# A change to a kernel

A Trainium2 kernel in Tile. Each change is traced through the code before it is run; then its result is given, and at the end why.

## The inputs

From the reference program:

~~~python
D_MODEL = 1024
BATCH = 1
SEQ = 512
DEPTH = 1
N_RET_HEADS = 8
RET_HEAD_DIM = D_MODEL // N_RET_HEADS
RET_WIDTH = N_RET_HEADS * RET_HEAD_DIM
RET_CHUNK = 128
ROPE_BASE = 10000.0
CONV_WIDTH = D_MODEL
CONV_GROUPS = 8
CONV_K = 3
FFN_HIDDEN = -(-8 * D_MODEL // (3 * 256)) * 256
EPS = 1e-6
N_MOD = 6
IN_SPLITS = [RET_WIDTH, RET_WIDTH, RET_WIDTH, RET_WIDTH,
             CONV_WIDTH, CONV_WIDTH, CONV_WIDTH,
             D_MODEL, D_MODEL]
IN_COLS = sum(IN_SPLITS)
N_DIFF_HEADS = 4
DIFF_HEAD_DIM = 64
DIFF_V_DIM = 2 * DIFF_HEAD_DIM
DIFF_WIDTH = N_DIFF_HEADS * DIFF_V_DIM
N_MLSTM_HEADS = 4
MLSTM_QK_DIM = 64
MLSTM_V_DIM = 128
MLSTM_WIDTH = N_MLSTM_HEADS * MLSTM_V_DIM
MIX_WIDTH = DIFF_WIDTH + MLSTM_WIDTH
CONV_WIDTH_2 = 4
CHUNK = 64
Q_BLOCK = 128
D_FF = 4 * D_MODEL
ROPE_THETA = 10000.0
IN_WIDTH = sum(IN_SIZES)
IN_OFFSETS = tuple(int(o) for o in np.cumsum(IN_SIZES)[:-1])
CONV_CH = 2 * N_MLSTM_HEADS * MLSTM_QK_DIM
_drawn_inputs = setup_inputs
def setup_inputs(seed=0):
    out = dict(first_inputs(seed))
    for name, value in second_inputs(seed + 1).items():
        if name != "x":
            out[name + "_2"] = value
    return out
def setup_inputs(seed=0):
    import zlib
    import numpy as np
    out = dict(_drawn_inputs(seed))
    spreads = {}
    factors = {'norm_mix_g': 8.0,
     'norm_ffn_g': 64.0,
     'conv_b_2': 8.0,
     'b_igate_2': 64.0,
     'lambda_k2_2': 6.128,
     'ret_w_out': 3.312}
    for name, (base, spread) in spreads.items():
        noise = np.random.default_rng([zlib.crc32(name.encode()), seed]).standard_normal(out[name].shape)
        drawn = base * np.exp(spread * noise) if base else spread * noise
        out[name] = __import__('jax').numpy.asarray(drawn.astype(out[name].dtype))
    for name, factor in factors.items():
        out[name] = (out[name] * factor).astype(out[name].dtype)
    return out
~~~

## The kernel

This version passes the check below. Parts that the changes do not touch are left out, as marked.

~~~python
import math
from contextlib import ExitStack
import concourse.bass as bass
import concourse.tile as tile
from concourse import mybir
from concourse._compat import with_exitstack
F32 = mybir.dt.float32
F32R = mybir.dt.float32r
I32 = mybir.dt.int32
AF = mybir.ActivationFunctionType
ALU = mybir.AluOpType
AX = mybir.AxisListType
P = 128
S = 512
D = 1024
KT = 8
NCH = 4
EPS = 1e-6
FF1 = 2816
KF1 = FF1 // P
FF2 = 4096
KF2 = FF2 // P
F_SPLIT = 16
W0 = 7
U_SPLIT = 10
DL = dict(
    rp=9.0, ro=6.0, rz=7.0, n1=2.2, n2=1.6, f1=2.5, f2=3.0, f3=2.0, g1=5.0, g2=1.5, g3=15.0, mb=5.0, mp=7.0, mz=9.0,
    d1=4.0, d2=2.0, d3=5.0, d4=5.0, d5=6.0, h1=4.0, h2=2.0, lanes=2, pool=0,
)
BUFS = dict(a=50, b=16, r=4)
TAGS = {n: "b" for n in (
    "dm rp0 rp1 rp2 rq0 rq1 rq2 roc rz ry md0 md1 md2 mp0 mp1 mp2 msq mnz mnt de dsq dp0 dp1 dp2 doc dnz scA scB "
    "s2q s3q s4q saq sbq r3s").split()}
TAGS.update({n: "r" for n in "qa qs ka ks dqa dqs dka dks cc u t0 modt mu mt fs ut xsq".split()})
PBUFS = dict(ps=4, pb=4)
PTAGS = {n: "pb" for n in (
    "cs xt rs0 rs1 rs2 rot ro rzt s2s s3s s4s sas sbs rfb rab r2b r3b r4b gb gg ge gm mb ms0 ms1 ms2 mo0 mo1 mzt "
    "ds dt dot do dzt yb ya").split()}
LAM_INIT = 0.8 - 0.6 * math.exp(-0.3 * 0)
AW = 520
V_NMG, V_NFG, V_FNG, V_PRE, V_POST, V_MLP = 0, 8, 16, 24, 32, 40
V_CW = 48
V_ADB = 72
V_CW2 = 120
V_CB2 = 136
V_DN = 140
V_MN = 141
V_N = 145
R_LAM, R_BI, R_BF = 0, 256, 260
R_N = 264
M_SHM, M_SCM, M_GTM, M_SHF, M_SCF, M_GTF = 0, 8, 16, 24, 32, 40
ADA_ORDER = [s for k in range(KT) for s in (M_SHM + k, M_SCM + k)] + [M_GTM + k for k in range(KT)]
ADA_ORDER += [s for k in range(KT) for s in (M_SHF + k, M_SCF + k)] + [M_GTF + k for k in range(KT)]
def _units():
    u = [("w0", k, W0 * P) for k in range(KT)]
    n = 0
    def main(count):
        nonlocal n
        u.extend(("ws", n + i, 1024) for i in range(count))
        n += count
    main(18 + 4 * 8 - 1 + 8 * 4 + 8)
    main(2 * KF1 + KF1)
    main(4)
    u.extend(("wm", i, 1040) for i in range(4))
    main(8 + 4 + 4 + 8 + 32 + 32)
    return u, n
@with_exitstack
def two_blocks_kernel(ctx: ExitStack, tc: tile.TileContext, args: dict, out: bass.AP, taps=None):
    nc = tc.nc
    taps = taps or {}
    const = ctx.enter_context(tc.tile_pool(name="const", bufs=1))
    pr = ctx.enter_context(tc.tile_pool(name="raw", bufs=6))
    pw = ctx.enter_context(tc.tile_pool(name="w", bufs=4))
    pa = ctx.enter_context(tc.tile_pool(name="a", bufs=1))
    pt = ctx.enter_context(tc.tile_pool(name="t", bufs=2))
    pp = ctx.enter_context(tc.tile_pool(name="ps", bufs=4, space=bass.MemoryType.PSUM))
    def A(name, dt=F32, w=S, tag=None):
        tag = tag or TAGS.get(name, "a")
        return pa.tile([P, AW], dt, tag=tag, name=name, bufs=BUFS[tag])[:, 0:w]
    def AR(name, w=S, tag=None):
        tag = tag or TAGS.get(name, "a")
        return A(name + "h", F32R, w, tag), A(name + "l", F32R, w, tag)
    def PS(name, tag=None):
        tag = tag or PTAGS.get(name, "ps")
        return pp.tile([P, S], F32, tag=tag, name=name, bufs=PBUFS[tag])
    def tap(name, ap):
        if name in taps:
            nc.sync.dma_start(out=taps[name], in_=ap)
    clock = [0.0]
    tasks = []
    def cost(n, passes=1):
        clock[0] += passes * max(n / 2.4 + 2.5, 107.0) / 1000.0
    def spawn(gen, delay=0.0):
        tasks.append([clock[0] + delay, gen])
        return tasks[-1]
    def advance(t):
        try:
            t[0] = clock[0] + next(t[1])
        except StopIteration:
            tasks.remove(t)
    def tick():
        for t in tasks:
            if t[0] <= clock[0]:
                advance(t)
                return
    waiting = []
    def queue(gen):
        def run():
            yield from gen
            lanes[0] -= 1
            start()
        waiting.append(run())
        start()
    lanes = [0]
    def start():
        while waiting and lanes[0] < DL["lanes"]:
            lanes[0] += 1
            spawn(waiting.pop(0))
    def finish(*which):
        while True:
            left = [t for t in tasks if not which or t in which]
            if not left:
                return
            t = min(left, key=lambda t: t[0])
            clock[0] = max(clock[0], t[0])
            advance(t)
    def mm3(o, a, b, first, last):
        cost(b[0].free_size(), 3)
        nc.tensor.matmul(o, a[0], b[0], start=first, stop=False)
        nc.tensor.matmul(o, a[0], b[1], start=False, stop=False)
        nc.tensor.matmul(o, a[1], b[0], start=False, stop=last)
    def split_hi(dst, src, scale=None, bias=None):
        kw = {}
        if scale is not None:
            kw["scale"] = scale
        if bias is not None:
            kw["bias"] = bias
        nc.scalar.activation(out=dst[0], in_=src, func=AF.Identity if kw else AF.Copy, **kw)
    def split_lo(dst, src, scale=None, bias=None, eng=None):
        if scale is None and bias is None:
            (eng or nc.vector).tensor_tensor(out=dst[1], in0=src, in1=dst[0], op=ALU.subtract)
        else:
            assert scale is None or bias is None
            nc.vector.scalar_tensor_tensor(
                out=dst[1], in0=src, scalar=bias if scale is None else scale, in1=dst[0],
                op0=ALU.add if scale is None else ALU.mult, op1=ALU.subtract,
            )
    def split(dst, src, scale=None, bias=None):
        split_hi(dst, src, scale, bias)
        split_lo(dst, src, scale, bias)
    units, _ = _units()
    raws, parts = {}, {}
    state = {"raw": 0, "hi": 0, "lo": 0, "next": 0, "ahead": 0, "pool": 0}
    SPLIT_AHEAD = 3
    def emit_raw(upto):
        while state["raw"] < min(upto, len(units)):
            i = state["raw"]
            name, idx, w = units[i]
            raws[i] = pr.tile([P, 1040], F32, tag="raw", name="raw")[:, 0:w]
            nc.sync.dma_start(out=raws[i], in_=args[name][idx])
            state["raw"] += 1
    def emit_hi(upto):
        while state["hi"] < min(upto, len(units)):
            i = state["hi"]
            emit_raw(i + 1)
            w = units[i][2]
            hi = pw.tile([P, 1040], F32R, tag="wh", name="wh")[:, 0:w]
            lo = pw.tile([P, 1040], F32R, tag="wl", name="wl")[:, 0:w]
            parts[i] = (hi, lo)
            split_hi(parts[i], raws[i])
            state["hi"] += 1
    def emit_lo(upto):
        while state["lo"] < min(upto, len(units)):
            i = state["lo"]
            emit_hi(i + 1)
            pool = state["pool"] and i % state["pool"] == 0
            split_lo(parts[i], raws.pop(i), eng=nc.gpsimd if pool else nc.vector)
            state["lo"] += 1
    def wnext(a, b, held=0):
        n = state["next"]
        state["next"] += 1
        ahead = state["ahead"]
        emit_hi(n + 1 + max(ahead - held, 0))
        emit_lo(n + max(ahead - max(held, 1) + 1, 1))
        hi, lo = parts.pop(n)
        return hi.rearrange("p (a b) -> p a b", a=a), lo.rearrange("p (a b) -> p a b", a=a)
    def proj_fm(o, act):
        h, l = wnext(KT, P)
        for k in range(KT):
            mm3(o, (h[:, k, :], l[:, k, :]), act[k], k == 0, k == KT - 1)
            tick()
    crow = pr.tile([P, 1040], F32, tag="raw", name="crow")[0:1, 0:D]
    nc.sync.dma_start(out=crow, in_=args["c"])
    vec = const.tile([P, V_N], F32, name="vec")
    nc.sync.dma_start(out=vec, in_=args["vec"])
    ident = const.tile([P, P], F32, name="ident")
    nc.sync.dma_start(out=ident, in_=args["ident"])
    ones = const.tile([P, P], F32, name="ones")
    nc.gpsimd.memset(ones, 1.0)
    mhalf = const.tile([P, 16], F32, name="mhalf")
    nc.gpsimd.memset(mhalf, -0.5)
    halfpi = const.tile([P, 1], F32, name="halfpi")
    nc.gpsimd.memset(halfpi, math.pi / 2)
    mod = const.tile([P, 48], F32, name="mod")
    gm = const.tile([P, 48], F32, name="gm")
    def small(name, w, dt=F32):
        return pt.tile([P, 8], dt, tag=name, name=name)[:, 0:w]
    def rstd(name, ssum, w, n=D):
        v = small(name + "v", w)
        nc.vector.tensor_scalar(out=v, in0=ssum, scalar1=1.0 / n, scalar2=EPS, op0=ALU.mult, op1=ALU.add)
        r = small(name + "r", w)
        nc.gpsimd.tensor_tensor(out=r, in0=v, in1=mhalf[:, 0:w], op=ALU.pow)
        return r
    ALL = slice(0, S)
    HALF = (slice(0, 256), slice(256, 512))
    class SumSq:
        def __init__(self, name, eng):
            self.name, self.eng, self.acc, self.last = name, eng, None, None
        def add(self, m, src, sl=ALL, scale=None):
            kw = {} if scale is None else {"scale": scale}
            q = {0: self.acc, KT - 1: self.last}.get(m)
            if q is None:
                q = A(self.name + "q")
                if m == 0:
                    self.acc = q
                elif m == KT - 1:
                    self.last = q
            nc.scalar.activation(out=q[:, sl], in_=src, func=AF.Square, **kw)
            if 0 < m < KT - 1:
                self.eng.tensor_tensor(out=self.acc[:, sl], in0=self.acc[:, sl], in1=q[:, sl], op=ALU.add)
        def done(self, chunks=range(NCH)):
            ps = PS(self.name + "s")
            for i, j in enumerate(chunks):
                c = slice(j * P, (j + 1) * P)
                nc.tensor.matmul(ps[:, i : i + 1], self.acc[:, c], ones[:, 0:1], start=True, stop=False)
                nc.tensor.matmul(ps[:, i : i + 1], self.last[:, c], ones[:, 0:1], start=False, stop=True)
                cost(1, 4)
            return ps[:, 0 : len(chunks)]
    def bcast_ps(name, r, n=NCH):
        ps = PS(name + "b")
        for j in range(n):
            nc.tensor.matmul(ps[:, j * P : (j + 1) * P], r[:, j : j + 1].to_broadcast([P, P]), ident, start=True, stop=True)
            cost(P, 2)
        return ps[:, 0 : n * P]
    def bcast(name, r):
        b = A(name + "b")
        nc.scalar.activation(out=b, in_=bcast_ps(name, r), func=AF.Copy)
        return b
    nc.scalar.activation(out=crow, in_=crow, func=AF.Silu)
    onesr = const.tile([1, P], F32R, name="onesr")
    nc.scalar.activation(out=onesr, in_=ones[0:1, :], func=AF.Copy)
    crs = [(A("ch", F32R)[0:1], A("cl", F32R)[0:1]) for _ in range(2)]
    cs = pr.tile([P, 1040], F32, tag="raw", name="cs")[:, 0:D]
    for j in range(2):
        split(crs[j], crow[:, j * S : (j + 1) * S])
        ps = PS("cs")
        for i in range(2):
            nc.tensor.matmul(ps, onesr, crs[j][i], start=i == 0, stop=i == 1)
        nc.scalar.activation(out=cs[:, j * S : (j + 1) * S], in_=ps, func=AF.Copy)
    ada_state = {"n": 0}
    def ada(count):
        for _ in range(count):
# ... lines 263 to 266 left out
            t = pr.tile([P, 1040], F32, tag="raw", name="adaw")[:, 0:D]
# ... lines 268 to 284 left out
    def part(t, sl):
        return tuple(x[:, sl] for x in t)
    ada(2)
    xtm = [[A("xtm"), A("xtm")] for j in range(NCH)]
# ... lines 289 to 291 left out
    def lagged(n, first, second, lag=2):
        for i in range(n + lag):
            if i < n:
                first(i)
            if i >= lag:
                second(i - lag)
    xsq = A("xsq")
    xr_ = [None] * NCH
    def chunk_rstd(j):
        s2 = small("xs2", 2)
        for g in range(2):
            nc.scalar.activation(out=xsq, in_=xtm[j][g], func=AF.Square, accum_out=s2[:, g : g + 1])
        s1 = small("xs1", 1)
        nc.vector.tensor_tensor(out=s1, in0=s2[:, 0:1], in1=s2[:, 1:2], op=ALU.add)
        xr_[j] = rstd("r1", s1, 1)
    def chunk_scale(j):
        for g in range(2):
            nc.vector.tensor_scalar(out=xtm[j][g], in0=xtm[j][g], scalar1=xr_[j], scalar2=None, op0=ALU.mult)
    def x_transposed(k):
        xt = PS("xt")
        for j in range(NCH):
            nc.tensor.transpose(xt[:, j * P : (j + 1) * P], xtm[j][k // 4][:, (k % 4) * P : (k % 4 + 1) * P], ident)
        return xt
    acc0 = [PS("acc", "ps" if i < 4 else "pb") for i in range(W0)]
    h = [AR("h") for k in range(KT)]
    with tc.manual_schedule(engines={mybir.EngineType.DVE, mybir.EngineType.Activation, mybir.EngineType.Pool}):
        lagged(NCH, chunk_rstd, chunk_scale, 1)
        xt = x_transposed(0)
        for k in range(KT):
# ... lines 321 to 329 left out
            for i in range(W0):
                mm3(acc0[i], (wh[:, i, :], wl[:, i, :]), h[k], k == 0, k == KT - 1)
                if i == 3 and k + 1 < KT:
                    xt = x_transposed(k + 1)
            if k + 1 < KT:
                ada(2)
    del xtm
    state["ahead"] = SPLIT_AHEAD
    freq = const.tile([P, 1], F32, name="freq")
    nc.sync.dma_start(out=freq, in_=args["freq"])
    posi = A("posi", I32)
    nc.sync.dma_start(out=posi, in_=args["pos"].broadcast_to([P, S]))
    rowv = const.tile([P, R_N], F32, name="rowv")
    nc.sync.dma_start(out=rowv, in_=args["rowv"].broadcast_to([P, R_N]))
    cv = []
    def conv_out(m, c_ps, u_ps, b_ps):
# ... lines 346 to 355 left out
        nc.vector.tensor_tensor(out=t0, in0=b_ps, in1=t0, op=ALU.mult)
        cv.append(t0)
    for m in range(2):
        conv_out(m, *acc0[3 * m : 3 * m + 3])
    sg0 = A("sg0")
    nc.scalar.activation(out=sg0, in_=acc0[6], func=AF.Silu)
    for m in range(2, KT):
        ps = []
        for i in range(3):
            p_ = PS("cvp")
            proj_fm(p_, h)
            ps.append(p_)
            ada(1)
        conv_out(m, *ps)
    posf = A("posf")
    nc.vector.tensor_copy(posf, posi)
# ... lines 372 to 389 left out
    def rope_pair(name, src, cos, sin, blk):
        a = A(name + "a")
        nc.vector.tensor_tensor(out=a, in0=src, in1=cos, op=ALU.mult)
        sw = A(name + "s")
        for p0 in range(0, P, 2 * blk):
            nc.scalar.activation(out=sw[p0 : p0 + blk], in_=src[p0 + blk : p0 + 2 * blk], func=AF.Copy)
            nc.scalar.activation(out=sw[p0 + blk : p0 + 2 * blk], in_=src[p0 : p0 + blk], func=AF.Copy)
        nc.vector.tensor_tensor(out=sw, in0=sw, in1=sin, op=ALU.mult)
        nc.vector.tensor_tensor(out=a, in0=a, in1=sw, op=ALU.add)
        o = AR(name)
        split(o, a)
        return o
    def proj_tm(act, e, n=256):
        w = [wnext(4, n, i) for i in range(2)]
        for j in range(NCH):
            for k in range(KT):
                wh, wl = w[k // 4]
                a = tuple(t[:, j * P : (j + 1) * P] for t in act[k])
                mm3(e[j], a, (wh[:, k % 4, :], wl[:, k % 4, :]), k == 0, k == KT - 1)
                if k % 2:
                    tick()
    yret = [None] * KT
    def scores_t(name, q, k):
        b0, b1, b2 = PS(name + "0"), PS(name + "1"), PS(name + "2")
        view = {0: b0, 1: b1[:, 0:384], 3: b1[:, 384:512], 2: b2[:, 0:256]}
        for n in (0, 1, 3, 2):
            kc = tuple(t[:, n * P : (n + 1) * P] for t in k)
            qc = tuple(t[:, n * P : S] for t in q)
            mm3(view[n], kc, qc, True, True)
        return view
    def transposed(name, z):
        zt = PS(name)
        for i in range(NCH):
            nc.tensor.transpose(zt[:, i * P : (i + 1) * P], z[:, i * P : (i + 1) * P], ident)
            cost(P)
        return zt
    def retention(hd, q, k, v, sg):
        dm = A("dm")
        nc.sync.dma_start(out=dm, in_=args["dmask"][:, hd, :])
        sc = scores_t("rs", q, k)
        t0, t1, t2 = A("rp0"), A("rp1"), A("rp2", w=256)
        tv = {0: t0, 1: t1[:, 0:384], 3: t1[:, 384:512], 2: t2}
        p0, p1, p2 = AR("rq0"), AR("rq1"), AR("rq2", w=256)
        for n, dst, src in ((0, p0, t0), (1, None, None), (3, p1, t1), (2, p2, t2)):
            nc.vector.tensor_tensor(out=tv[n], in0=sc[n], in1=dm[:, 0 : S - n * P], op=ALU.mult)
            if dst is not None:
                split(dst, src)
        pv = {0: p0, 1: tuple(t[:, 0:384] for t in p1), 3: tuple(t[:, 384:512] for t in p1), 2: p2}
        yield DL["rp"]
        ot = PS("rot")
        for n in range(NCH):
            mm3(ot[:, n * P : S], v[n], pv[n], n == 0, n == NCH - 1)
        oc = A("roc")
        nc.scalar.activation(out=oc, in_=ot, func=AF.Copy)
        yield DL["ro"]
        o = transposed("ro", oc)
        st = pt.tile([P, NCH, 6], F32, tag="st", name="st")
        mv = pt.tile([P, NCH, 2], F32, tag="mv", name="mv")
# ... lines 448 to 452 left out
        for i in range(NCH):
# ... lines 454 to 456 left out
            )
        yield DL["rz"]
        zt = transposed("rzt", z)
        y = A("ry")
# ... lines 461 to 463 left out
    def v_out(e2):
        vt = []
        for b in e2:
            t = AR("v")
            split(t, b)
            vt.append(t)
        return [
            [tuple(t[:, (n % 2) * 256 + hd * P : (n % 2) * 256 + (hd + 1) * P] for t in vt[n // 2]) for n in range(NCH)]
            for hd in range(2)
        ]
    v = None
    state["pool"] = DL["pool"]
    for hd in range(8):
        qk = []
        for nm in ("q", "k"):
            p_ = PS("qk")
            proj_fm(p_, h)
            qk.append(rope_pair(nm, p_, cos1, sin1, 64))
            ada(1)
        if hd % 2 == 0:
# ... lines 484 to 486 left out
        if hd:
            p_ = PS("gr")
            proj_fm(p_, h)
            sg = A("sg")
            nc.scalar.activation(out=sg, in_=p_, func=AF.Silu)
# ... lines 492 to 496 left out
    def merge_b(m):
        t = []
        for _ in range(2):
            p_ = PS("g")
            proj_fm(p_, h)
            s_ = A("sgm")
            nc.scalar.activation(out=s_, in_=p_, func=AF.Sigmoid)
            t.append(s_)
        yb = PS("yb")
        proj_fm(yb, cv)
        nc.vector.tensor_tensor(out=t[1], in0=yb, in1=t[1], op=ALU.mult)
        gates[m] = t
    def merge_a(m):
        ya = PS("ya")
        proj_fm(ya, yret)
        t = gates.pop(m)
        nc.vector.tensor_tensor(out=t[0], in0=ya, in1=t[0], op=ALU.mult)
        nc.vector.tensor_tensor(out=t[0], in0=t[0], in1=t[1], op=ALU.add)
        merged[m] = AR("mg", tag="b" if 2 * m + 2 <= BUFS["b"] - 2 else "a")
        split(merged[m], t[0])
    state["pool"] = 0
    for m in range(KT):
        t = AR("cv")
# ... lines 520 to 522 left out
    merge_b(1)
    finish()
    ada(48)
    for m in range(2, KT):
# ... lines 527 to 530 left out
    def halves_last(acts, lastk, n_m, evac, ssq, chain):
        w = [wnext(KT, P, i) for i in range(2)]
        for hf in range(2):
            b = PS("hl")
            for i in range(2):
                o = b[:, i * 256 : (i + 1) * 256]
                for n, k in enumerate(lastk):
                    mm3(o, (w[i][0][:, k, :], w[i][1][:, k, :]), part(acts[k], HALF[hf]), n == 0, n == KT - 1)
                    tick()
                evac(6 + i, o, HALF[hf])
            spawn(chain(hf))
    def norm_chain(name, ssq, then):
        def chain(hf):
            yield DL["n1"]
            s_ = ssq.done(range(2 * hf, 2 * hf + 2))
            r = rstd(name, s_, 2)
            yield DL["n2"]
            then(hf, bcast_ps(name, r, 2), r)
        return chain
    def first_tiles(outs, acts):
        w = [wnext(KT, P, i) for i in range(len(outs))]
        for hf in range(2):
            while tasks and len(tasks) > 1 - hf:
                finish(tasks[0])
            for k in range(KT):
                for o, (wh, wl) in zip(outs, w):
                    mm3(o[:, HALF[hf]], (wh[:, k, :], wl[:, k, :]), part(acts[k], HALF[hf]), k == 0, k == KT - 1)
                tick()
    ss = SumSq("s2", nc.gpsimd)
    x1 = []
    for m in range(KT):
        xr = A("xr")
        nc.sync.dma_start(out=xr, in_=args["xT"][:, m, :])
        x1.append(xr)
    def mix_evac(m, p_, sl):
        nc.vector.scalar_tensor_tensor(
            out=x1[m][:, sl], in0=p_, scalar=mod[:, M_GTM + m : M_GTM + m + 1], in1=x1[m][:, sl],
            op0=ALU.mult, op1=ALU.add,
        )
        ss.add(m, x1[m][:, sl], sl)
    for m in range(KT - 2):
        p_ = PS("mo")
        proj_fm(p_, merged)
        mix_evac(m, p_, ALL)
    h = [AR("h2") for _ in range(KT)]
# ... lines 576 to 578 left out
        def scaled(k):
            t[k] = A("modt", w=256)
            nc.vector.scalar_tensor_tensor(
                out=t[k], in0=x1[k][:, sl], scalar=gm[:, M_SCF + k : M_SCF + k + 1], in1=rb, op0=ALU.mult, op1=ALU.mult
            )
            split_hi(part(h[k], sl), t[k], bias=mod[:, M_SHF + k : M_SHF + k + 1])
        def low(k):
            split_lo(part(h[k], sl), t[k], bias=mod[:, M_SHF + k : M_SHF + k + 1])
            t[k] = None
# ... lines 588 to 591 left out
    def ftag(i):
        return "b" if i < BUFS["b"] - 2 else "a"
    def ffn_out(m, pg, pu):
        t = A("fs", tag="r" if m < F_SPLIT else ftag(F_SPLIT + m))
        nc.scalar.activation(out=t, in_=pg, func=AF.Silu)
        nc.vector.tensor_tensor(out=t, in0=pu, in1=t, op=ALU.mult)
        if m < F_SPLIT:
            o = AR("f", tag=ftag(2 * m))
            split(o, t)
            f.append(o)
        else:
            f.append(t)
    ps = [PS("fg"), PS("fu"), PS("fg")]
    first_tiles(ps, h)
    ffn_out(0, ps[0], ps[1])
    for m in range(1, KF1):
        pg = ps[2]
        if m > 1:
            pg = PS("fg")
            proj_fm(pg, h)
        pu = PS("fu")
        proj_fm(pu, h)
        ffn_out(m, pg, pu)
    del h
    g12 = const.tile([P, KT], F32, name="g12")
# ... lines 617 to 620 left out
    for m in range(KT):
        p_ = PS("dn")
        for k in range(KF1):
# ... lines 624 to 626 left out
            if m == 0 and k + 4 < KF1 and k + 4 >= F_SPLIT:
                t = f[k + 4]
                f[k + 4] = AR("f")
                split(f[k + 4], t)
            mm3(p_, (w[0][:, i % 8, :], w[1][:, i % 8, :]), f[k], k == 0, k == KF1 - 1)
        nc.vector.scalar_tensor_tensor(
            out=x1[m], in0=p_, scalar=mod[:, M_GTF + m : M_GTF + m + 1], in1=x1[m], op0=ALU.mult, op1=ALU.add
        )
        hh = AR("h3")
        split(hh, x1[m], scale=g12[:, m : m + 1])
        h.append(hh)
        ssa.add(m, x1[m])
        ssb.add(m, x1[m], scale=vec[:, V_FNG + m : V_FNG + m + 1])
    del f
    rtm = const.tile([P, NCH], F32, name="rtm")
    cos2, sin2 = A("cos2"), A("sin2")
    nc.sync.dma_start(out=cos2, in_=args["cos2"])
    nc.sync.dma_start(out=sin2, in_=args["sin2"])
    nrm = {}
    def factors():
        yield DL["f1"]
        sa_, sb_ = ssa.done(), ssb.done()
        ra = rstd("ra", sa_, NCH)
        rsq = small("rsq", NCH)
        nc.vector.tensor_tensor(out=rsq, in0=ra, in1=ra, op=ALU.mult)
        nc.vector.tensor_tensor(out=rsq, in0=rsq, in1=sb_, op=ALU.mult)
        rbn = rstd("rb", rsq, NCH)
        nc.vector.tensor_tensor(out=rtm, in0=ra, in1=rbn, op=ALU.mult)
        yield DL["f2"]
        nrm["rf"] = bcast("rf", rtm)
        yield 1.0
        rab = bcast_ps("ra", ra)
        for t in (cos2, sin2):
            nc.vector.tensor_tensor(out=t, in0=t, in1=nrm["rf"], op=ALU.mult)
        for m in range(KT):
            yield DL["f3"]
            nc.vector.scalar_tensor_tensor(
                out=x1[m], in0=x1[m], scalar=vec[:, V_FNG + m : V_FNG + m + 1], in1=rab, op0=ALU.mult, op1=ALU.mult
            )
    fac = spawn(factors())
    mqk = []
    def mqk_evac(m, p_):
        u = A("mu", w=S + 3)
        nc.gpsimd.memset(u[:, 0:3], 0.0)
        nc.vector.tensor_tensor(out=u[:, 3 : S + 3], in0=p_, in1=nrm["rf"], op=ALU.mult)
        wv = [vec[:, V_CW2 + 4 * t + m : V_CW2 + 4 * t + m + 1] for t in range(4)]
        t0 = A("mt")
        nc.vector.tensor_scalar(
            out=t0, in0=u[:, 0:S], scalar1=wv[0], scalar2=vec[:, V_CB2 + m : V_CB2 + m + 1], op0=ALU.mult, op1=ALU.add
        )
        for t in range(1, 4):
            nc.vector.scalar_tensor_tensor(out=t0, in0=u[:, t : S + t], scalar=wv[t], in1=t0, op0=ALU.mult, op1=ALU.add)
        nc.scalar.activation(out=t0, in_=t0, func=AF.Silu)
        o = AR("mqk")
        split(o, t0)
        mqk.append(o)
    ps = []
    state["pool"] = DL["pool"]
    for m in range(4):
        p_ = PS("mqk")
        proj_fm(p_, h)
        ps.append(p_)
        if m:
            if "rf" not in nrm:
                finish(fac)
            for i in range(len(mqk), m + 1):
                mqk_evac(i, ps[i])
    mvt = [(A("mvh", F32R, AW), A("mvl", F32R)) for _ in range(NCH)]
    gate = const.tile([P, 2, NCH, 4], F32, name="gate")
    for g in range(2):
        vb = [PS("mv", "pb" if g else "ps") for _ in range(NCH)]
        proj_tm(h, [b[:, 0:260] for b in vb], n=260)
        for j in range(NCH):
            r = rtm[:, j : j + 1]
            hi = mvt[j][0].rearrange("p (h e) -> p h e", h=4)[:, 2 * g : 2 * g + 2, :]
            lo = mvt[j][1].rearrange("p (h e) -> p h e", h=4)[:, 2 * g : 2 * g + 2, :]
            nc.vector.scalar_tensor_tensor(
                out=gate[:, g, j, :], in0=vb[j][:, 256:260], scalar=r, in1=rowv[:, R_BI + 4 * g : R_BI + 4 * g + 4],
                op0=ALU.mult, op1=ALU.add,
            )
            split((hi[:, :, 0:P], lo), vb[j][:, 0:256].rearrange("p (h e) -> p h e", h=2), scale=r)
            nc.scalar.activation(
                out=hi[:, :, P : P + 2], in_=ones[:, 0:4].rearrange("p (h e) -> p h e", h=2), func=AF.Copy
            )
    def g16(name):
        return const.tile([P, 16], F32, name=name)
    gi = gate[:, 0].rearrange("p a b -> p (a b)")
    gf = gate[:, 1].rearrange("p a b -> p (a b)")
    gb = const.tile([P, 32], F32, name="gb")
    gem = g16("gem")
    gbias = const.tile([P, NCH, NCH, 4], F32, name="gbias")
    mneg = A("mneg")[0:4]
    def gate_chain():
        ga, gz, gs, gq, gl = (g16(n) for n in ("ga", "gz", "gs", "gq", "gl"))
        nc.vector.scalar_tensor_tensor(out=ga, in0=gf, scalar=-1.0, in1=gf, op0=ALU.mult, op1=ALU.max)
        nc.scalar.activation(out=gz, in_=ga, func=AF.Exp, scale=-1.0)
        nc.vector.tensor_scalar(out=gq, in0=gz, scalar1=2.0, scalar2=None, op0=ALU.add)
        nc.vector.reciprocal(out=gq, in_=gq)
        nc.vector.tensor_tensor(out=gs, in0=gz, in1=gq, op=ALU.mult)
        nc.vector.tensor_tensor(out=gq, in0=gs, in1=gs, op=ALU.mult)
        nc.vector.tensor_scalar(out=gl, in0=gq, scalar1=2.0 / 17, scalar2=2.0 / 15, op0=ALU.mult, op1=ALU.add)
        for n in (13, 11, 9, 7, 5, 3, 1):
            nc.vector.tensor_tensor(out=gl, in0=gl, in1=gq, op=ALU.mult)
            nc.vector.tensor_scalar(out=gl, in0=gl, scalar1=2.0 / n, scalar2=None, op0=ALU.add)
        nc.vector.tensor_tensor(out=gl, in0=gl, in1=gs, op=ALU.mult)
        nc.vector.tensor_scalar(out=ga, in0=gf, scalar1=0.0, scalar2=None, op0=ALU.min)
        nc.vector.tensor_tensor(out=gl, in0=ga, in1=gl, op=ALU.subtract)
        tri = const.tile([P, P], F32, name="tri")
        nc.gpsimd.affine_select(
            out=tri, in_=ones, pattern=[[1, P]], compare_op=ALU.is_ge, fill=0.0, base=0, channel_multiplier=-1
        )
        yield DL["g1"]
        bps = PS("gb")
        nc.tensor.matmul(bps[:, 0:16], tri, gl, start=True, stop=True)
        nc.tensor.matmul(bps[:, 16:32], ones, gl, start=True, stop=True)
        gps = PS("gg")
        for J in range(NCH):
            nc.tensor.matmul(gps[0:4, J : J + 1], gl[:, 4 * J : 4 * J + 4], ones[:, 0:1], start=True, stop=True)
        cost(P, 8)
        nc.vector.tensor_copy(gb, bps[:, 0:32])
        ge = g16("ge")
        nc.vector.tensor_tensor(out=ge, in0=gi, in1=gb[:, 0:16], op=ALU.subtract)
        gg = const.tile([4, NCH], F32, name="gg")
        nc.vector.tensor_copy(gg, gps[0:4, 0:NCH])
        yield DL["g2"]
        eps_ = PS("ge")
        for J in range(NCH):
            nc.tensor.transpose(eps_[0:4, J * P : (J + 1) * P], ge[:, 4 * J : 4 * J + 4], ident)
            cost(P)
        sA, sB = A("scA")[0:4], A("scB")[0:4]
        nc.vector.tensor_copy(sA, eps_[0:4, :])
        step = 1
        while step < P:
            a3 = sA.rearrange("p (j c) -> p j c", j=NCH)
            b3 = sB.rearrange("p (j c) -> p j c", j=NCH)
            nc.vector.tensor_copy(b3[:, :, 0:step], a3[:, :, 0:step])
            nc.vector.tensor_tensor(out=b3[:, :, step:P], in0=a3[:, :, step:P], in1=a3[:, :, 0 : P - step], op=ALU.max)
            sA, sB = sB, sA
            step *= 2
        carry = const.tile([4, NCH], F32, name="carry")
        nc.vector.memset(carry, 0.0)
        for J in range(NCH):
            c = slice(J * P, (J + 1) * P)
            nc.vector.tensor_scalar(out=sB[:, c], in0=sA[:, c], scalar1=carry[:, J : J + 1], scalar2=None, op0=ALU.max)
            if J + 1 < NCH:
                nc.vector.tensor_tensor(
                    out=carry[:, J + 1 : J + 2], in0=sB[:, (J + 1) * P - 1 : (J + 1) * P], in1=gg[:, J : J + 1], op=ALU.add
                )
        nc.vector.tensor_scalar(out=mneg, in0=sB, scalar1=-1.0, scalar2=None, op0=ALU.mult)
        split(mn, mneg)
        for K in range(NCH):
            nc.vector.tensor_copy(gbias[:, K, K, :], ge[:, 4 * K : 4 * K + 4])
            for J in range(K + 1, NCH):
                nc.vector.tensor_tensor(
                    out=gbias[:, K, J, :], in0=gbias[:, K, J - 1, :], in1=gb[:, 16 + 4 * (J - 1) : 16 + 4 * J], op=ALU.add
                )
        yield DL["g3"]
        mps = PS("gm")
        for J in range(NCH):
            nc.tensor.transpose(mps[:, 4 * J : 4 * J + 4], mneg[:, J * P : (J + 1) * P], ident[0:4, 0:4])
            cost(P)
        nc.vector.tensor_tensor(out=gem, in0=mps[:, 0:16], in1=gb[:, 0:16], op=ALU.subtract)
        nc.scalar.activation(out=gem, in_=gem, func=AF.Exp)
    mn = (A("mnh", F32R)[0:4], A("mnl", F32R)[0:4])
    sel = A("sel", F32R)[0:4]
    nc.scalar.activation(
        out=sel.rearrange("p (a b) -> p a b", a=4), in_=ident[0:4, 0:4].unsqueeze(2).to_broadcast([4, 4, P]), func=AF.Copy
    )
    gated = spawn(gate_chain())
    omix = [None] * KT
    def head_norm(name, o, ssq, inv=None):
        if inv is not None:
            t = small(name + "t", NCH)
            nc.vector.tensor_tensor(out=t, in0=inv, in1=inv, op=ALU.mult)
            nc.vector.tensor_tensor(out=t, in0=t, in1=ssq, op=ALU.mult)
            ssq = t
        r = rstd(name, ssq, NCH, n=P)
        if inv is not None:
            nc.vector.tensor_tensor(out=r, in0=r, in1=inv, op=ALU.mult)
        z = A(name + "z")
        for i in range(NCH):
            nc.vector.tensor_scalar(
                out=z[:, i * P : (i + 1) * P], in0=o[i], scalar1=r[:, i : i + 1], scalar2=None, op0=ALU.mult
            )
        return z
    mz = [None] * 4
    def mlstm(hd):
        q = tuple(t[(hd % 2) * 64 : (hd % 2) * 64 + 64] for t in mqk[hd // 2])
        k = tuple(t[(hd % 2) * 64 : (hd % 2) * 64 + 64] for t in mqk[2 + hd // 2])
        while gated in tasks:
            yield 0.5
        mb = PS("mb")
        for i in range(2):
            nc.tensor.matmul(mb, sel[:, hd * P : (hd + 1) * P], mn[i], start=i == 0, stop=i == 1)
        cost(S, 2)
        d0, d1, d2 = A("md0"), A("md1"), A("md2", w=256)
        dv = {0: d0, 1: d1[:, 0:384], 3: d1[:, 384:512], 2: d2}
        for K in (0, 1, 3, 2):
            for J in range(K, NCH):
                nc.scalar.activation(
                    out=dv[K][:, (J - K) * P : (J - K + 1) * P], in_=mb[:, J * P : (J + 1) * P], func=AF.Exp,
                    bias=gbias[:, K, J, hd : hd + 1],
                )
            nc.gpsimd.affine_select(
                out=dv[K][:, 0:P], in_=dv[K][:, 0:P], pattern=[[1, P]], compare_op=ALU.is_ge, fill=0.0, base=0,
                channel_multiplier=-1,
            )
        yield DL["mb"]
        sc = scores_t("ms", q, k)
        p0, p1, p2 = AR("mp0"), AR("mp1"), AR("mp2", w=256)
        for K, dst, src in ((0, p0, d0), (1, None, None), (3, p1, d1), (2, p2, d2)):
            nc.vector.scalar_tensor_tensor(
                out=dv[K], in0=sc[K], scalar=64.0**-0.5, in1=dv[K], op0=ALU.mult, op1=ALU.mult
            )
            if dst is not None:
                split(dst, src)
        pv = {0: p0, 1: tuple(t[:, 0:384] for t in p1), 3: tuple(t[:, 384:512] for t in p1), 2: p2}
        yield DL["mp"]
        ob = [PS("mo0"), PS("mo1")]
        o = [ob[i // 2][:, (i % 2) * 256 : (i % 2) * 256 + 130] for i in range(NCH)]
        den = small("mden", NCH)
        ssq = small("mssq", NCH)
        for i in range(NCH):
            for n in range(i + 1):
                a = tuple(t[:, (i - n) * P : (i - n + 1) * P] for t in pv[n])
                vh = mvt[n][0][:, hd * 130 : hd * 130 + 130]
                vl = mvt[n][1][:, hd * P : (hd + 1) * P]
                nc.tensor.matmul(o[i], a[0], vh, start=n == 0, stop=False)
                nc.tensor.matmul(o[i][:, 0:P], a[0], vl, start=False, stop=False)
                nc.tensor.matmul(o[i], a[1], vh, start=False, stop=n == i)
                cost(P, 3)
        sq = A("msq")
        dcp = small("mdc", NCH)
        for i in range(NCH):
            nc.scalar.activation(
                out=sq[:, i * P : (i + 1) * P], in_=o[i][:, 0:P], func=AF.Square, accum_out=ssq[:, i : i + 1]
            )
            nc.vector.tensor_copy(dcp[:, i : i + 1], o[i][:, P : P + 1])
        nc.vector.scalar_tensor_tensor(out=den, in0=dcp, scalar=-1.0, in1=dcp, op0=ALU.mult, op1=ALU.max)
        nc.vector.tensor_tensor(
            out=den, in0=den, in1=gem.rearrange("p (j h) -> p j h", h=4)[:, :, hd], op=ALU.max
        )
        inv = small("minv", NCH)
        nc.vector.reciprocal(out=inv, in_=den)
        z = head_norm("mn", [t[:, 0:P] for t in o], ssq, inv)
        yield DL["mz"]
        mz[hd] = A("mz")
        nc.scalar.activation(
            out=mz[hd], in_=transposed("mzt", z), func=AF.Identity, scale=vec[:, V_MN + hd : V_MN + hd + 1]
        )
    lam = const.tile([P, 4], F32, name="lam")
    lscr = const.tile([P, 64], F32, name="lscr")
    for i in range(2):
        nc.vector.tensor_tensor_reduce(
            out=lscr, in0=rowv[:, R_LAM + 128 * i : R_LAM + 128 * i + 64],
            in1=rowv[:, R_LAM + 128 * i + 64 : R_LAM + 128 * i + 128], scale=1.0, scalar=0.0,
            op0=ALU.mult, op1=ALU.add, accum_out=lam[:, i : i + 1],
        )
    tc.keep_in_program_order(nc.scalar.activation(out=lam[:, 0:2], in_=lam[:, 0:2], func=AF.Exp))
    nc.vector.tensor_tensor(out=lam[:, 2:3], in0=lam[:, 1:2], in1=lam[:, 0:1], op=ALU.subtract)
    nc.vector.tensor_scalar(out=lam[:, 2:3], in0=lam[:, 2:3], scalar1=LAM_INIT, scalar2=None, op0=ALU.subtract)
    nlam = lam[:, 2:3]
    dng = const.tile([P, 1], F32, name="dng")
    nc.vector.tensor_scalar(out=dng, in0=vec[:, V_DN : V_DN + 1], scalar1=1.0 - LAM_INIT, scalar2=None, op0=ALU.mult)
    cmask = const.tile([P, P], F32, name="cmask")
    nc.gpsimd.memset(cmask, 0.0)
    nc.gpsimd.affine_select(
        out=cmask, in_=cmask, pattern=[[-1, P]], compare_op=ALU.is_ge, fill=-1e30, base=0, channel_multiplier=1
    )
    def diff(hd, q, k, v):
        ssq = small("dssq", NCH)
        sq = A("dsq")
        es = {}
        def probs(i):
            n = (i + 1) * P
            e = []
            mx = small("dmx", 2)
            nb = small("dnb", 2)
            l = small("dl", 2)
            for cpt in range(2):
                rows = slice(cpt * 64, cpt * 64 + 64)
                sc = PS("ds")
                mm3(
                    sc[:, 0:n], tuple(t[rows, i * P : n] for t in q), tuple(t[rows, 0:n] for t in k), True, True
                )
                nc.vector.tensor_tensor(out=sc[:, i * P : n], in0=sc[:, i * P : n], in1=cmask, op=ALU.add)
                nc.vector.reduce_max(out=mx[:, cpt : cpt + 1], in_=sc[:, 0:n], axis=AX.X)
                nc.vector.tensor_scalar(
                    out=nb[:, cpt : cpt + 1], in0=mx[:, cpt : cpt + 1], scalar1=-0.125, scalar2=None, op0=ALU.mult
                )
                t = A("de", w=n)
                nc.scalar.activation(
                    out=t, in_=sc[:, 0:n], func=AF.Exp, scale=0.125, bias=nb[:, cpt : cpt + 1],
                    accum_out=l[:, cpt : cpt + 1],
                )
                e.append(t)
            nc.vector.reciprocal(out=l, in_=l)
            nc.vector.tensor_tensor(out=l[:, 1:2], in0=l[:, 1:2], in1=nlam, op=ALU.mult)
            nc.vector.tensor_scalar(out=e[0], in0=e[0], scalar1=l[:, 0:1], scalar2=None, op0=ALU.mult)
            nc.vector.scalar_tensor_tensor(
                out=e[0], in0=e[1], scalar=l[:, 1:2], in1=e[0], op0=ALU.mult, op1=ALU.add
            )
            es[i] = e[0]
        p0, p1, p2 = AR("dp0"), AR("dp1"), AR("dp2", w=256)
        pv = {0: p0, 1: tuple(t[:, 0:384] for t in p1), 3: tuple(t[:, 384:512] for t in p1), 2: p2}
        probs(0)
        for i in range(NCH):
            yield DL["d1"]
            if i + 1 < NCH:
                probs(i + 1)
            yield DL["d2"]
            tp = PS("dt")
            for j in range(i + 1):
                nc.tensor.transpose(tp[:, j * P : (j + 1) * P], es[i][:, j * P : (j + 1) * P], ident)
                cost(P)
            for j in range(i + 1):
                split(part(pv[j], slice((i - j) * P, (i - j + 1) * P)), tp[:, j * P : (j + 1) * P])
        yield DL["d3"]
        ot = PS("dot")
        for n in range(NCH):
            mm3(ot[:, n * P : S], v[n], pv[n], n == 0, n == NCH - 1)
        oc = A("doc")
        nc.scalar.activation(out=oc, in_=ot, func=AF.Copy)
        yield DL["d4"]
        o = transposed("do", oc)
        for i in range(NCH):
            nc.scalar.activation(
                out=sq[:, i * P : (i + 1) * P], in_=o[:, i * P : (i + 1) * P], func=AF.Square,
                accum_out=ssq[:, i : i + 1],
            )
        z = head_norm("dn", [o[:, i * P : (i + 1) * P] for i in range(NCH)], ssq)
        yield DL["d5"]
        omix[hd] = AR("om")
        split(omix[hd], transposed("dzt", z), scale=dng)
    dv = []
    def dqk_proj():
        res = []
        for nm in ("dq", "dk"):
            p_ = PS(nm)
            proj_fm(p_, h)
            res.append(rope_pair(nm, p_, cos2, sin2, 32))
        return res
    def dv_proj():
# ... lines 970 to 972 left out
        for b in range(2):
            t = AR("dvt")
            for c in range(2):
                cs_ = slice(c * 256, (c + 1) * 256)
                split(tuple(x[:, cs_] for x in t), vb[b][:, cs_], scale=rtm[:, 2 * b + c : 2 * b + c + 1])
            vt.append(t)
        for hd in range(2):
            dv.append(
                [tuple(t[:, (n % 2) * 256 + hd * P : (n % 2) * 256 + (hd + 1) * P] for t in vt[n // 2]) for n in range(NCH)]
            )
    for hd in range(4):
# ... lines 984 to 994 left out
    for hd in range(4):
        p_ = PS("mo")
        proj_fm(p_, h)
        t = A("mos")
        nc.vector.tensor_tensor(out=t, in0=p_, in1=nrm["rf"], op=ALU.mult)
        nc.scalar.activation(out=t, in_=t, func=AF.Sigmoid)
        mo.append(t)
    del h
    finish()
    for hd in range(4):
        nc.vector.tensor_tensor(out=mo[hd], in0=mo[hd], in1=mz[hd], op=ALU.mult)
        omix[4 + hd] = AR("om")
        split(omix[4 + hd], mo[hd])
    state["pool"] = 0
    ss = SumSq("s3", nc.gpsimd)
    ss4 = SumSq("s4", nc.gpsimd)
    mixed = [A("mix") for m in range(KT)]
    def wo_evac(m, p_, sl):
        nc.scalar.activation(out=mixed[m][:, sl], in_=p_, func=AF.Identity, scale=vec[:, V_POST + m : V_POST + m + 1])
        ss.add(m, p_, sl)
    for m in range(KT - 2):
        p_ = PS("wo")
        proj_fm(p_, omix)
        wo_evac(m, p_, ALL)
    x2 = mixed
# ... lines 1020 to 1025 left out
        def first(m):
            nc.gpsimd.tensor_tensor(out=mixed[m][:, sl], in0=mixed[m][:, sl], in1=rs, op=ALU.mult)
            nc.vector.tensor_tensor(out=mixed[m][:, sl], in0=mixed[m][:, sl], in1=x1[m][:, sl], op=ALU.add)
            split_hi(part(h[m], sl), x2[m][:, sl], scale=vec[:, V_MLP + m : V_MLP + m + 1])
# ... lines 1030 to 1037 left out
    def r4_chain():
        yield DL["h1"]
        s_ = ss4.done()
        r = rstd("r4", s_, NCH)
        yield DL["h2"]
        nc.scalar.activation(out=r4b, in_=bcast_ps("r4", r), func=AF.Copy)
    x2t = [[None, None] for _ in range(NCH)]
    def x2_transpose(j, g):
        tp = PS("xt")
        for i in range(4):
            nc.tensor.transpose(tp[:, i * P : (i + 1) * P], x2[4 * g + i][:, j * P : (j + 1) * P], ident)
            cost(P)
        t = A("x2t")
        nc.scalar.activation(out=t, in_=tp, func=AF.Copy)
        x2t[j][g] = t
    u = []
    def up_evac(m, p_):
        t = A("ut", tag="r" if m < U_SPLIT else "a")
        nc.vector.tensor_tensor(out=t, in0=p_, in1=r4b, op=ALU.mult)
        nc.vector.scalar_tensor_tensor(out=t, in0=t, scalar=0.0, in1=t, op0=ALU.max, op1=ALU.mult)
        if m < U_SPLIT:
            o = AR("u", tag=ftag(2 * m))
            split(o, t)
            u.append(o)
        else:
            u.append(t)
    first = [PS("up") for _ in range(3)]
    first_tiles(first, h)
    r4t = spawn(r4_chain())
    p_ = PS("up")
    proj_fm(p_, h)
    first.append(p_)
    finish(r4t)
    for m in range(4):
        up_evac(m, first[m])
    for m in range(4, KF2):
        p_ = PS("up")
        proj_fm(p_, h)
        up_evac(m, p_)
        if m < 12:
# ... lines 1078 to 1082 left out
    for j in range(2):
        nc.sync.dma_start(out=g5[j], in_=args["g5"][:, j * S : (j + 1) * S].broadcast_to([P, S]))
    acc = [[PS("d2", "ps" if j < 2 else "pb") for _ in range(2)] for j in range(NCH)]
    def down(j, k, uk, w):
        for g in range(2):
            mm3(
                acc[j][g], tuple(t[:, j * P : (j + 1) * P] for t in uk),
                tuple(t[:, g * S : (g + 1) * S] for t in w), k == 0, k == KF2 - 1,
            )
    TAIL = 3
    tail = []
    for k in range(KF2):
# ... lines 1095 to 1101 left out
        wh, wl = wnext(1, D, max(k - (KF2 - TAIL), 0))
# ... lines 1103 to 1106 left out
        else:
            tail.append((k, uk, w))
    for j in range(NCH):
        for k, uk, w in tail:
# ... lines 1111 to 1125 left out
def _f32(v):
    import numpy as np
    return np.float32(v)
_OUT = ((S, D), "float32")
def _arrays(inputs):
    import numpy as np
    g = {n: np.asarray(a) for n, a in inputs.items()}
    def col(a, n):
        return a.reshape(n, P).T
    def fm(w, m):
        kt = w.shape[0] // P
        return w.reshape(kt, P, -1)[:, :, m * P : (m + 1) * P].transpose(1, 0, 2).reshape(P, kt * P)
    def tm(w, c0):
        t = w[:, c0 : c0 + 256].reshape(KT, P, 256)
        return [t[4 * i : 4 * i + 4].transpose(1, 0, 2).reshape(P, 1024) for i in range(2)]
# ... lines 1141 to 1149 left out
    tiles = [t for m in range(2) for t in (c0 + m, u0 + m, b0 + m)] + [g0]
# ... lines 1151 to 1172 left out
    def dqk(m):
        return [fm(w_in2, m), fm(w_in2, 4 + m)]
# ... lines 1175 to 1208 left out
    out["cos2"] = np.tile(np.cos(ang), (4, 1)).astype(f32)
    out["sin2"] = np.tile(np.concatenate([-np.sin(ang), np.sin(ang)]), (2, 1)).astype(f32)
    out["ident"] = np.eye(P, dtype=f32)
    return {n: np.ascontiguousarray(a) for n, a in out.items()}
def kernel(**inputs):
# ... lines 1214 to 1218 left out
    args = {
        n: nc.dram_tensor(f"in_{n}", a.shape, mybir.dt.from_np(a.dtype), kind="ExternalInput").ap()
        for n, a in arrays.items()
    }
    out = nc.dram_tensor("out_0_dram", _OUT[0], mybir.dt.from_np(np.dtype(_OUT[1])), kind="ExternalOutput").ap()
# ... lines 1224 to 1228 left out
~~~

## The check

Each version is built for the chip and then run in the instruction-level simulator with its race detector on. The run must end, and the outputs must be finite and agree with the reference within bounds. A version can fail by a data race, a semaphore race, a deadlock, NaN or inf, wrong values, a read of memory that it has not written, or a refusal by the build. The simulator fills memory that was never written with NaN and refuses most reads of bytes that still belong to an earlier tile. Tile gives a tile its slot at its first write; tiles of one tag take their slots in the order in which the code first writes them, while other ready work may be reordered; a deadlock over slots is found when the kernel is built.

## Change 1, to the kernel above

~~~diff
--- before.py
+++ after.py
@@ -27,7 +27,7 @@
     rp=9.0, ro=6.0, rz=7.0, n1=2.2, n2=1.6, f1=2.5, f2=3.0, f3=2.0, g1=5.0, g2=1.5, g3=15.0, mb=5.0, mp=7.0, mz=9.0,
     d1=4.0, d2=2.0, d3=5.0, d4=5.0, d5=6.0, h1=4.0, h2=2.0, lanes=2, pool=0,
 )
-BUFS = dict(a=50, b=16, r=4)
+BUFS = dict(a=46, b=20, r=4)
 TAGS = {n: "b" for n in (
     "dm rp0 rp1 rp2 rq0 rq1 rq2 roc rz ry md0 md1 md2 mp0 mp1 mp2 msq mnz mnt de dsq dp0 dp1 dp2 doc dnz scA scB "
     "s2q s3q s4q saq sbq r3s").split()}
~~~

### Trace

1. The diff has one hunk: `BUFS = dict(a=50, b=16, r=4)` becomes `a=46, b=20, r=4`. It touches SBUF tags "a" and "b" of pool `pa`. Through `BUFS["b"]` it also moves the tag choice in `merge_a` and `ftag`. No PSUM tag, semaphore, shape or index changes.

2. Space: 50+16+4 = 70 slots before and 46+20+4 = 70 after, each [P, 520] of 4 bytes. The SBUF total is unchanged, so space closes.

3. Does `merge_a` still fit in "b"? The rule is `2 * m + 2 <= BUFS["b"] - 2`. Before, m = 0..6 took "b" (14 slots). Now m = 0..7 does (2*7+2 = 16 <= 18), which is 16 slots. `s2q` adds acc and last, giving 18 of 20. This closes.

4. FFN 1, tag "a" while `h2` is live: pairs now take "b" for 2m < 18, so m = 0..8. Pairs m = 9..15 use 14 "a" slots and singles m = 16..21 use 6. With `x1` 8 and `h2` 16 the sum is 44 of 46 (before: 18+6+8+16 = 48 of 50). This closes.

5. FFN 1 down: 44 `f` tiles, 18 of them in "b", leave 26 in "a". With `x1` that is 34, so 12 slots remain for `h3`, the same 12 as before (50-30-8). The last `h3` pairs may wait while the matmuls of m = 7 run from PSUM and release `f`. "b" keeps two slots beyond `f` in both versions. No new shortage arises.

6. MLP up: `h` 16, pair m = 9 in "a" 2, `x2`/`x2t` 8, `r4b` 1, total 27. That leaves 19 slots for the `ut` singles. Before, it was 16+6+8+1 = 31, also leaving 19. The last three `ut` can wait in PSUM. The shift balances here because these tags follow `BUFS["b"]`.

7. Which phases do not follow `BUFS["b"]`? Retention and merge hold `h` 16, `cv` pairs 16, `yret` pairs and gates `sgm` 4. The tag of `yret` is left out (retention is partly left out), so this phase is not used for the verdict, though it looks tight.

8. The mLSTM gate phase is printed. At least these "a" tiles are live when `gate_chain` reaches `split(mn, mneg)`:
 - `x1`: 8, from `A("xr")`, added again to `mixed` near the end.
 - `h3`: 16, read later by `dqk_proj` and by the `mo` projections, before `del h`.
 - `cos2`, `sin2`: 2, read by `rope_pair(nm, p_, cos2, sin2, 32)`.
 - `rfb`: 1, read by `in1=nrm["rf"]` for `mos`. The name is in `PTAGS` only, so its SBUF tile takes "a".
 - `mqk`: 4 pairs, 8, read in `mlstm`.
 - `mvt`: 4 of `mvh` and 4 of `mvl`, 8, read in `mlstm`.
 - `sel`: 1, written before `gated = spawn(gate_chain())`.
 - `mneg`: 1, then `mnh` 1 and `mnl` 1.
 None of these names is in `TAGS`.

9. Sum: 8+16+2+1+8+8 = 43; `sel` makes 44, `mneg` 45, `mnh` 46, `mnl` 47. At 50 slots this fits. At 46 `mnl` gets no slot. `split_lo` writes it from `mneg` and `mnh`, so neither of those can be released first.

10. Could reordered work free a slot, as in step 5? `mqk`, `mvt` and `sel` wait for `mlstm`, whose first matmuls read `mn[i]` including `mnl`. `cos2`, `sin2` and `h3` end with later projections. Those need `AR("dk")`, `AR("dvt")`, `A("mos")` and every `AR("dq")` but the first, tag "a", first written after `mnl`. Without them the rope temporaries in "r" (4 slots) and the PSUM projection slots stay held, so the projections stop before the last `h3` read. `rfb` ends with `mos`. `x1` waits for `wo`, hence for `omix`. Nothing leads back to a free slot.

11. Does the order in unseen lines 984-994 matter? They dispatch heads after the `gated` spawn. A `dq` or `dv` tile placed earlier would only add to the 43; none of the listed tiles can end before `mnl`. The count stands.

12. Data hazards: the slots stay managed by tag and the tag choice moves whole tiles, so no bytes are shared in a new way. No race, stale read or changed arithmetic arises.

13. Weighing: the phases tied to `BUFS["b"]` balance. The gate phase needs at least 47 "a" slots at once against 46, on every schedule, and the merge phase may hit the same shortage earlier. Either way the forecast is a slot wait that never ends, found when the kernel is built.

Verdict before the run: it deadlocks (chance of passing: 3 in 100).

### Result

The version deadlocked.

~~~text
DeadlockException: Deadlock detected!
Tile sgm_3505 (needed by I-3506, InstActivation from kernel.py::503) is waiting for a slot of tag 'a' of pool 'a' (bufs=46); all of that tag's slots are held by cvh_3395, cvh_3399, cvh_3403, cvh_3407, cvh_3411, cvh_3415, cvh_3419, cvh_3423, cvl_3396, cvl_3400, cvl_3404, cvl_3408, cvl_3412, cvl_3416, cvl_3420, cvl_3424, hh_142, hh_144, hh_146, hh_148, hh_150, hh_152, hh_154, hh_156, hl_143, hl_145, hl_147, hl_149, hl_151, hl_153, hl_155, hl_157, yrh_1834, yrh_2053, yrh_2379, yrh_2597, yrh_2923, yrh_3141, yrh_3489, yrl_1835, yrl_2054, yrl_2380, yrl_2598, yrl_2924, yrl_3142, yrl_3490.
Tile g_3757 (needed by I-3764, InstMatmult from kernel.py::129) is waiting for a slot of tag 'ps' of pool 'ps' (bufs=4); all of that tag's slots are held by g_3427, g_3507, g_3611, g_3655.
Tile wh_3793 (needed by I-3795, InstActivation from kernel.py::138) is waiting for a slot of tag 'wh' (without tag= or offset=, a tile's tag is its name) of pool 'w' (bufs=4); all of that tag's slots are held by wh_3614, wh_3658, wh_3691, wh_3760.
Tile ya_3855 (needed by I-3862, InstMatmult from kernel.py::129) is waiting for a slot of tag 'pb' of pool 'ps' (bufs=4); all of that tag's slots are held by ya_3720, yb_3555, yb_3688, yb_3823.
Tile raw_3991 (needed by I-3992, InstDMACopy from kernel.py::160) is waiting for a slot of tag 'raw' (without tag= or offset=, a tile's tag is its name) of pool 'raw' (bufs=6); all of that tag's slots are held by raw_3791, raw_3824, raw_3856, raw_3893, raw_3926, raw_3959.
If the tiles on a line above must be live at the same time, raise bufs= for their tag or give some of them another tag.
  line 1224, in kernel: with tile.TileContext(nc) as tc:
~~~

## Trying a fix

The message's first line has `sgm_3505` waiting for tag "a": 16 `cv`, 16 `h` and 14 `yr` tiles fill 46 slots. Cutting `a=50` to 46 did this. The eighth `yr` pair, likely also "a", must follow, and `ya` needs all eight; `h` and `cv` are read until `merge_b(7)`. Two gates make 16+16+16+2 = 50. The other lines follow from that wait. Step 9's 47 tiles at the gates are a second shortage. Both phases must borrow the four added "b" slots. The repair sends `sgm` and two `cv` pairs there, leaving 16+12+16 = 44 in "a", and later `rfb`, `sel`, `mnh`, `mnl`, leaving 43 of step 9's 47. Those four live through the tight part.

~~~diff
--- before.py
+++ after.py
@@ -31,5 +31,5 @@
 TAGS = {n: "b" for n in (
     "dm rp0 rp1 rp2 rq0 rq1 rq2 roc rz ry md0 md1 md2 mp0 mp1 mp2 msq mnz mnt de dsq dp0 dp1 dp2 doc dnz scA scB "
-    "s2q s3q s4q saq sbq r3s").split()}
+    "s2q s3q s4q saq sbq r3s sgm rfb sel mnh mnl").split()}
 TAGS.update({n: "r" for n in "qa qs ka ks dqa dqs dka dks cc u t0 modt mu mt fs ut xsq".split()})
 PBUFS = dict(ps=4, pb=4)
@@ -517,5 +517,5 @@
     state["pool"] = 0
     for m in range(KT):
-        t = AR("cv")
+        t = AR("cv", tag="b" if m < 2 else "a")
         split(t, cv[m])
         cv[m] = t
~~~

Merge needs 44 of 46 in "a". In "b", 4 `cv` and 4 `sgm` leave 12 for the last retention head, whose first stage takes 10; near `merge_b(7)` the likely peak is 12 `mg` + 4 `sgm` + 4 `cv` = 20. Of the tiles of step 8 the gate phase holds 43 in "a", and it keeps 16 "b" slots for its temporaries, as before the change. The unseen merge order and dispatch of heads, with no spare slot in "b", are the risk; a pass is likelier. Chance of passing: 80 in 100.

The patched version passed the check.

The run confirms that the build ends and the check passes; the patched version was not run on a chip. The patch cures both shortages for the check and keeps `a=46, b=20`. It gives up the four spare "b" slots. The gate-phase names were not tested alone, so their need is not proven. "Both phases must borrow" is too strong: giving up the cut in "a" would also do. The eighth `yr` pair, the merge order and the dispatch of the later heads rested on left-out lines.

## Why change 1 failed

A full tag makes the next tile of that tag wait for a release, and the wait never ends when every release lies behind that tile. The rule comes from the description of the check and the message. Before the change the four further "a" slots covered, by the count above, two gate tiles and the eighth `yr` pair. The larger "b" alone gave nothing at that point, because `sgm`, `cv` and `h` were absent from `TAGS`.

On a chip. The build stops while the instructions are being ordered, so no program exists and nothing reaches a chip.

The trace in hindsight. The forecast was right, but by another phase than the reported one. Steps 8 to 10 decided it: they count at least 47 "a" tiles at `mnl`. No run tested that count alone, since the build reports the merge phase and the patched version relieves both.

Step 7 named the reported phase and set it aside: "this phase is not used for the verdict". The tag of `yret` rested on left-out lines, and the message settles it for seven pairs. Step 13 kept that earlier shortage as a possibility.

To carry over. When slots move from one tag to another at a constant total, add up the long-lived tiles of the shrunken tag in each phase, starting with the earliest. Tiles whose tag does not follow the changed constant get no slot of the larger tag until they are moved to it.
